# A change to a kernel

A Trainium2 kernel in Tile. Each change is traced through the code before it is run; then its result is given, and at the end why.

## The inputs

From the reference program:

~~~python
D_MODEL = 1024
BATCH = 1
SEQ = 256
DEPTH = 2
GRID_W = 64
CTX_LEN = 256
HEAD_DIM = 64
MIX_WIDTH = D_MODEL
A_HEADS = MIX_WIDTH // (2 * HEAD_DIM)
A_WIDTH = A_HEADS * HEAD_DIM
DECAY_LORA = 64
ICLR_LORA = 64
GATE_LORA = 128
B_HEADS = MIX_WIDTH // (2 * HEAD_DIM)
B_KV_HEADS = 2
WINDOW = 128
BLOCK = 128
C_HEADS = MIX_WIDTH // (2 * HEAD_DIM)
NA_KH = 8
NA_KW = 16
NA_QC = 16
NA_KC = 32
D_HEADS = MIX_WIDTH // (2 * HEAD_DIM)
D_KV_HEADS = 2
D_FF = 4 * D_MODEL
ROPE_BASE = 10000.0
NORM_EPS = 1e-6
GN_EPS = 64e-5
NEG_INF = -1e30
ATTN_SCALE = HEAD_DIM ** -0.5
N_EVEN = (DEPTH + 1) // 2
N_ODD = DEPTH // 2
A_IN = 3 * A_WIDTH + 2 * DECAY_LORA + 2 * ICLR_LORA + GATE_LORA
B_IN = (B_HEADS + 2 * B_KV_HEADS) * HEAD_DIM
C_IN = 3 * C_HEADS * HEAD_DIM
D_IN = (D_HEADS + 2 * D_KV_HEADS) * HEAD_DIM
EVEN_IN = A_IN + B_IN
ODD_IN = C_IN + D_IN
DEPTH_2 = 1
NSA_HEADS = 8
NSA_KV_GROUPS = 2
NSA_GROUP = NSA_HEADS // NSA_KV_GROUPS
NSA_HEAD_DIM = 64
ROPE_THETA = 500000.0
def setup_inputs(seed=0):
    out = dict(first_inputs(seed))
    for name, value in second_inputs(seed + 1).items():
        if name != "x":
            out[name + "_2"] = value
    return out
def setup_inputs(seed=0):
    import zlib
    import numpy as np
    out = dict(_drawn_inputs(seed))
    spreads = {}
    factors = {'a_w2': 8.0,
     'a_a0': 4.377,
     'a_gn_w': 3.195,
     'a_gn_b': 6.48,
     'b_sink': 8.0,
     'd_q_gain': 8.0,
     'd_k_gain': 8.0,
     'norm_mix_w_2': 4.207,
     'cmp_pe_k_2': 64.0,
     'cmp_pe_v_2': 64.0,
     'ret_gn_w_2': 8.0,
     'norm_ffn_w_2': 13.117,
     'ffn_conv_b_2': 26.881,
     'norm_final_w_2': 7.788,
     'c_rpb': 3.006}
    for name, (base, spread) in spreads.items():
        noise = np.random.default_rng([zlib.crc32(name.encode()), seed]).standard_normal(out[name].shape)
        drawn = base * np.exp(spread * noise) if base else spread * noise
        out[name] = jnp.asarray(drawn.astype(out[name].dtype))
    for name, factor in factors.items():
        out[name] = (out[name] * factor).astype(out[name].dtype)
    return out
~~~

## The kernel

This version passes the check below. Parts that the changes do not touch are left out, as marked.

~~~python
import math
from contextlib import ExitStack
import numpy as np
import concourse.bass as bass
import concourse.tile as tile
from concourse import mybir
from concourse._compat import with_exitstack
F32 = mybir.dt.float32
F32R = mybir.dt.float32r
AF = mybir.ActivationFunctionType
OP = mybir.AluOpType
AX = mybir.AxisListType
PSUM = bass.MemoryType.PSUM
NEG = -1e30
EPS = 1e-6
GN_EPS = 64e-5
CDEC = math.exp(-0.5)
def _const_tables():
# ... lines 19 to 49 left out
    on = (d < 16)[:, None]
# ... lines 51 to 76 left out
    ws = np.clip(qc - 8, 0, 48)
# ... lines 78 to 95 left out
_CGRP = {
    "c0": ["ident", "ones2", "hsel", "hsel2", "p_ax", "ax_cos", "ax_sin", "bandA", "bandB"],
    "c1": ["gm_f", "gm_b", "lv_f", "lv_b", "sc_f", "sc_b", "i64"],
# ... lines 99 to 101 left out
_COFF, _CSIZE = {}, {}
for _g, _names in _CGRP.items():
    _o = 0
    for _n in _names:
        _COFF[_n] = (_g, _o, _TAB[_n].shape[1])
        _o += _TAB[_n].shape[1]
    _CSIZE[_g] = _o
_PV = {}
_pvn = 0
for _n, _len in [
# ... lines 112 to 118 stand in the diff
    _PV[_n] = (_pvn, _len // 128)
    _pvn += _len // 128
_NPV = _pvn
@with_exitstack
def body(ctx: ExitStack, tc: tile.TileContext, A, out, dbg=None):
# ... lines 124 to 133 stand in the diff
        def take(name):
            b = banks[n[0] % len(banks)]
            n[0] += 1
            return psp.tile([128, 512], F32, name=name, tag=f"b{b}")
        return take
# ... lines 139 to 145 stand in the diff
    def load_const(g, pool):
        t_ = pool.tile([128, _CSIZE[g]], F32, name="cst_" + g)
        G.dma_start(t_, A["const_" + g])
# ... lines 149 to 158 stand in the diff
    neghalf = cp.tile([128, 16], F32, name="neghalf")
    G.memset(neghalf, -0.5)
    def rsqrt(x, scale, eps, n, name):
        r = sm.tile([128, n], F32, name=name, tag=f"rs{n}")
        G.tensor_scalar(r, x, scale, eps, op0=OP.mult, op1=OP.add)
# ... lines 164 to 172 stand in the diff
    def wchunk(W, r0, kt, c0, n):
        raw, _ = wraw(W, r0, kt, c0, n)
        hi = hl[0].tile([128, 1024], F32R, name="whi", tag="whi")
        lo = hl[0].tile([128, 1024], F32R, name="wlo", tag="wlo")
        tot = kt * n
        S.activation(hi[:, :tot], raw[:, :tot], AF.Copy)
        V.tensor_tensor(lo[:, :tot], raw[:, :tot], R(hi[:, :tot]), op=OP.subtract)
        r3 = lambda t_: t_[:, :tot].rearrange("p (k c) -> p k c", k=kt)
        return r3(hi), r3(lo)
    def wrows(W, r0, kt, c0, n=512):
        o = []
        for q in range(0, kt, 2):
            m = min(2, kt - q)
            h_, l_ = wchunk(W, r0 + q * 128, m, c0, n)
            o += [(h_[:, x, :], l_[:, x, :]) for x in range(m)]
        return o
    def mmW(p_, wh, wl, xh, xl, first, last):
        T.matmul(p_, wh, xh, start=first, stop=False)
        T.matmul(p_, wh, xl, start=False, stop=False)
        T.matmul(p_, wl, xh, start=False, stop=last)
    def mmX(p_, xh, xl, wh, wl, first, last):
# ... lines 194 to 200 stand in the diff
        while i < len(cols):
            take = [cols[i]]
            if i + 1 < len(cols) and cols[i + 1][0] == cols[i][0] + cols[i][1]:
                take.append(cols[i + 1])
            i += len(take)
# ... lines 206 to 212 stand in the diff
            for h in range(nh):
                a = lo_t + h * step
                for k0, (wh, wl) in chs:
                    o = 0
                    for (cc, w, tag), p_ in zip(take, pts):
                        for k in range(ks):
                            mmW(p_[:w, a - lo_t:a - lo_t + step], wh[:, k, o:o + w], wl[:, k, o:o + w],
                                xh[:, k0 + k, a:a + step], xl[:, k0 + k, a:a + step], k0 + k == 0, k0 + k == kt - 1)
                        o += w
            for (cc, w, tag), p_ in zip(take, pts):
                evac(tag, p_)
    def split(dst_h, dst_l, src):
        S.activation(dst_h, src, AF.Copy)
        V.tensor_tensor(dst_l, src, R(dst_h), op=OP.subtract)
    adaT = [cp.tile([128, 48, 2], F32, name=f"adaT{l}") for l in range(2)]
    sT = cp.tile([128, 8, 32], F32, name="sT")
    G.memset(sT, 0.0)
    for i, n in enumerate(("c", "c_ctx")):
        th = sm.tile([128, 8], F32, name="sth", tag="sth", bufs=1)
        S.activation(th, vec(n), AF.Tanh, scale=0.5)
# ... lines 233 to 242 stand in the diff
        r = sm.tile([128, 512], F32, name="adar", tag="junk4", bufs=1)
        S.activation(r, p_, AF.Copy)
        q_ = B_A("psA2")
        for b in range(4):
            T.transpose(q_[:, b * 128:(b + 1) * 128], r[:, b * 128:(b + 1) * 128], ident)
        a_ = sm.tile([128, 4, 2], F32, name="adas", tag="adas", bufs=2)
        V.tensor_reduce(a_, q_.rearrange("p (b g r) -> p b r g", b=4, g=4)[:, :, 0:2, :], axis=AX.X, op=OP.add)
        o, _w = _PV["b_ada"]
# ... lines 251 to 312 stand in the diff
        opened.append(cm)
        return cm, cm.__enter__()
    def cpool(*cms):
        for cm in cms:
            opened.remove(cm)
            cm.__exit__(None, None, None)
    def close_all():
# ... lines 320 to 349 stand in the diff
    lora = mix.tile([128, 3, 512], F32, name="lora")
    rkv = {}
    def pT_of(j):
        if j >= 12:
            return lora[:, j - 12, :]
        if j not in rkv:
            rkv[j] = mix.tile([128, 512], F32, name=f"rkv{j}", tag="rkv"[j // 4] + "T", bufs=4)
        return rkv[j]
    s3 = lambda ap: ap.rearrange("p (s t) -> p s t", s=2)
    def evac_a(j, p_):
        d_ = pT_of(j)
        S.activation(d_, p_, AF.Identity, scale=c0m[:, j:j + 1])
        V.scalar_tensor_tensor(s3(d_)[:, :, 1:256], s3(p_)[:, :, 0:255], vec("a_mu_prev", j, 1), s3(d_)[:, :, 1:256],
                               op0=OP.mult, op1=OP.add)
        V.scalar_tensor_tensor(s3(d_)[:, :, 0:255], s3(p_)[:, :, 1:256], vec("a_mu_next", j, 1), s3(d_)[:, :, 0:255],
                               op0=OP.mult, op1=OP.add)
        if j == 12:
            S.activation(d_, d_, AF.Tanh)
# ... lines 368 to 376 stand in the diff
        b_ = pool.tile([128, 256], F32, name="ropeb", tag="ropeb", bufs=2)
        V.tensor_tensor(b_, p_[:, :256], cst[sname], op=OP.mult)
        V.tensor_tensor(x, x, cst[cname], op=OP.mult)
        V.tensor_tensor(x, x, b_, op=OP.add)
    def v_rows(dst, src, n):
        p_ = B_P("psV")
        for i in range(n):
            T.transpose(p_[:, i * 128:(i + 1) * 128], src[:, i * 128:(i + 1) * 128], ident)
        S.activation(dst, p_[:, :n * 128].rearrange("p (i f) -> p i f", i=n), AF.Copy)
# ... lines 386 to 388 left out
    def evac_b(tag, p_):
        nm, t = tag
        if nm == "q":
            S.activation(qB[:, t, :], p_, AF.Copy, scale=0.125)
            rope_T(sm, qB[:, t, 256:512], "p_ax", "ax_cos", "ax_sin")
        elif nm == "k":
            S.activation(kB[:, 0, :], p_, AF.Copy)
            rope_T(sm, kB[:, 0, 256:512], "p_ax", "ax_cos", "ax_sin")
            swap_halves(kB[:, 1, :], kB[:, 0, :])
        else:
            v_ = sm.tile([128, 512], F32, name="vtmp", tag="junk4", bufs=1)
# ... lines 400 to 407 stand in the diff
        for pr in range(2):
            hs = heads[2 * pr:2 * pr + 2]
            pts, nm = [], sm.tile([128, 2], F32, name="nm", tag="nm")
            for x, hd in enumerate(hs):
                p_ = B_S("psS")
                pts.append(p_)
                for kap, o in kf(hd):
                    T.matmul(p_[:, o:o + kap.shape[-1]], qf(hd), kap, start=True, stop=flip is None)
                if flip is not None:
                    ap, o, n = flip(hd)
                    T.matmul(p_[:, o:o + n], cst["flip"], ap, start=False, stop=True)
                if bias is not None:
                    for ap, o, n in bias(hd):
# ... lines 421 to 428 left out
            for x, hd in enumerate(hs):
                sc = 1.0 if rq is None else rq(hs)[:, x:x + 1]
                S.activation(P[:, x, :], pts[x][:, :nk], AF.Exp, bias=nm[:, x:x + 1], scale=sc,
                             accum_out=sums[:, x:x + 1])
# ... lines 433 to 454 left out
        V.tensor_tensor(dst_l, ov, R(dst_h), op=OP.subtract)
    moB = [mob.tile([128, 4, 512], F32R, name=n) for n in ("moBh", "moBl")]
    nsink = cp.tile([128, 8], F32, name="nsink")
    G.dma_start(nsink, bass.AP(tensor=A["b_sink"].tensor, offset=A["b_sink"].offset, ap=[[0, 128], [1, 8]]))
    V.tensor_scalar(nsink, nsink, -1.0, None, op0=OP.mult)
    def b_attn():
        for seq in (0, 1):
            for i in range(2):
                for g in range(2):
                    tok = seq * 256 + i * 128
                    heads = [4 * g + x for x in range(4)]
                    qf = lambda hd: qB[64 * (hd % 2):64 * (hd % 2) + 64, hd // 2, tok:tok + 128]
                    def kf(hd):
                        t_ = kB[64 * (hd % 2):64 * (hd % 2) + 64, 0 if hd % 2 == g else 1, :]
                        return [(t_[:, 0:256], 0)] if seq == 0 else [(t_, 0)]
                    vf = lambda hd, j: vBn[:, j, g * 64:g * 64 + 64]
                    bias = None
                    if seq:
                        m_ = cst["bandA"] if i == 0 else cst["bandB"]
                        o = 256 + 128 if i == 0 else 256
                        bias = lambda hd: [(m_, o, 128)]
                    attn4(at, heads, qf, kf, vf, 512 if seq else 256,
                          moB[0][:, 2 * g:2 * g + 2, tok:tok + 128], moB[1][:, 2 * g:2 * g + 2, tok:tok + 128],
                          sink=lambda hs: nsink[:, hs[0]:hs[0] + 2], bias=bias)
# ... lines 479 to 490 stand in the diff
    hw0 = mix.tile([128, 8], F32, name="hw0")
    ha0 = mix.tile([128, 8], F32, name="ha0")
    hka = mix.tile([128, 4], F32, name="hka")
    hkb = mix.tile([128, 4], F32, name="hkb")
    V.tensor_scalar(hw0, vec("a_w0"), 0.5, None, op0=OP.mult)
    V.tensor_scalar(ha0, vec("a_a0"), 0.5, None, op0=OP.mult)
    V.tensor_scalar(hka, vec("a_k_a"), 0.5, None, op0=OP.mult)
# ... lines 498 to 500 left out
    def kappa(t):
        kk = kkt[t] = mix.tile([128, 512], F32, name=f"kk{t}", tag="kk", bufs=2)
        S.activation(kk, pT_of(4 + t), AF.Identity, scale=vec("a_k_k", t, 1))
        sq = rw.tile([128, 512], F32, name="sq", tag="sqk")
        V.tensor_tensor(sq, kk, kk, op=OP.mult)
# ... lines 506 to 512 left out
        p_ = B_PREP("psr")
# ... lines 514 to 517 left out
        p_ = B_PREP("psr")
        T.matmul(p_, cst["hsel2"][0:2, :], rnT, start=True, stop=True)
        V.tensor_tensor(kk, kk, p_, op=OP.mult)
# ... lines 521 to 524 left out
    for t_ in S0s:
# ... lines 526 to 530 left out
    for t_ in TPs + SPs:
# ... lines 532 to 536 left out
    def rwkv_par(n, t, d, s):
# ... lines 538 to 548 left out
        S.activation(sg, pw, AF.Tanh, scale=0.5, bias=hw0[:, col:col + 1])
        G.tensor_scalar(sg, sg, 1.0, 1.0, op0=OP.mult, op1=OP.add)
# ... lines 551 to 556 left out
        S.activation(E1, cs, AF.Exp, scale=-hc)
        lam = tl([128, 4], "lam", f"lam{y}")
        G.tensor_copy(lam, c4(E1)[:, :, 63 if d == 0 else 0])
        G.tensor_tensor(sg, cs, sg, op=OP.subtract)
        S.activation(sg, sg, AF.Exp, scale=-hc)
        S.activation(cs, cs, AF.Exp, scale=hc)
# ... lines 563 to 565 left out
        S.activation(ic, pa, AF.Tanh, scale=0.5, bias=ha0[:, col:col + 1])
# ... lines 567 to 574 left out
        G.tensor_scalar(b_, b_, 0.5, 0.0, op0=OP.mult, op1=OP.add)
# ... lines 576 to 604 left out
        p_ = pp("pbk")
# ... lines 606 to 612 left out
        p_ = pp("pkv")
# ... lines 614 to 637 left out
        G.tensor_tensor(f4(Sx), f4(GA), lvb(0), op=OP.mult)
# ... lines 639 to 675 left out
        a, s0 = (1, 0) if d == 0 else (0, 1)
# ... lines 677 to 680 left out
    def rwkv_rec(n, t, d, s, st):
# ... lines 682 to 684 left out
        order = [0, 1, 2, 3] if d == 0 else [3, 2, 1, 0]
# ... lines 686 to 703 left out
        for e in range(2):
            src = yp[0:64].rearrange("p (c e) h x -> p c e (h x)", e=2)[:, :, e, :]
            dst = yN[HF[e], 2 * s:2 * s + 2, :]
            if d == 0:
                S.activation(dst, src, AF.Copy)
            else:
                V.tensor_tensor(dst, dst, src, op=OP.add)
    def rwkv_out(t):
        y3 = yNt[t].rearrange("p i (h x) -> p (i h) x", h=2)
        yf = yNt[t].rearrange("p i x -> p (i x)")
        mu = sm.tile([128, 8], F32, name="mu", tag="mu")
        V.tensor_reduce(mu, y3, axis=AX.X, op=OP.add)
        V.tensor_scalar(mu, mu, 1.0 / 64, None, op0=OP.mult)
        V.tensor_tensor(y3, y3, mu[:, :, None].to_broadcast([128, 8, 64]), op=OP.subtract)
        sq = rw.tile([128, 512], F32, name="sqy", tag="sq")
        S.activation(sq, yf, AF.Square)
        va = sm.tile([128, 8], F32, name="va", tag="va")
# ... lines 721 to 733 stand in the diff
    moA = [mob.tile([128, 4, 512], F32R, name=n) for n in ("moAh", "moAl")]
    later = [(0, j) for j in range(4, 12)] + [(1, j) for j in range(12)]
    n = 0
    for t in range(4):
        if t == 0:
            kappa(0)
        for s in range(2):
            for d in range(2):
# ... lines 742 to 744 left out
                for a in later[len(later) * (n - 1) // 16:len(later) * n // 16]:
                    ada_chunk(*a)
# ... lines 747 to 751 left out
    cpool(cm_rw, cm_mix)
    if dbg == "mix0":
        for t in range(8):
            m_ = (moA if t < 4 else moB)[0]
            nc.sync.dma_start(out[0, 128 * (t % 2):128 * (t % 2) + 128, (t // 2) * 256:(t // 2) * 256 + 256],
                              R(m_[:, t % 4, 256:512]))
# ... lines 758 to 782 stand in the diff
        S.activation(hh, r_, AF.Square)
        G.tensor_tensor(r_, r_, r_, op=OP.mult)
        V.tensor_tensor(hl_, r_, R(hh), op=OP.subtract)
# ... lines 786 to 805 stand in the diff
        hl_ = ff.tile([128, 4, n], F32R, name="hlo", tag="hlo", bufs=2)
        gemm_T(A["w_ff1"][l], [(b * 512 + j * 128, 128, j) for j in range(4)], uh, ul,
               lambda j, p_: ff1_evac(ff, hh[:, j, :], hl_[:, j, :], p_[:, :n], n), halves=halves, toks=(0, n))
        return hh, hl_
    nxt = ff1_block(0, 0, 512, 2)
    for b in range(8):
# ... lines 812 to 814 left out
        ws = [wrows(A["w_ff2"][0], b * 512, 4, ch * 512) for ch in range(2)]
        for i in range(4):
            for ch in range(2):
                p_ = B_F2("pf2")
                for k in range(4):
                    mmX(p_, hh[:, k, i * 128:(i + 1) * 128], hlo[:, k, i * 128:(i + 1) * 128], *ws[ch][k], k == 0,
                        k == 3)
                a_ = acc[:, i, ch * 512:(ch + 1) * 512]
                if b == 0:
                    S.activation(a_, p_, AF.Copy)
                else:
# ... lines 826 to 836 stand in the diff
            nc.sync.dma_start(out[0, i * 128:(i + 1) * 128, :], h[2 + i])
        close_all()
        return
    cpool(cm_un)
    cm_mo, mop = opool("mo1", side="left")
    cm_mx, mx = opool("mx1", side="left")
    cm_at, at = opool("at1", side="right")
# ... lines 844 to 851 left out
    W_in = A["w_in_odd"][0]
    def rows_gemm(W, c0, n, tiles, evac):
        ws = wrows(W, 0, 8, c0, n)
# ... lines 855 to 859 left out
    gemm_T(W_in, [(512 + t * 128, 128, t) for t in range(4)], uh, ul, lambda t, p_: S.activation(kC[:, t, :], p_, AF.Copy),
           halves=2)
# ... lines 862 to 868 left out
    def c_attn(i, g):
# ... lines 870 to 877 left out
        half = lambda hd: slice(64 * (hd % 2), 64 * (hd % 2) + 64)
# ... lines 879 to 886 left out
    def evac_qd(t, p_):
# ... lines 888 to 890 left out
        s_ = B_P("pssq")
# ... lines 892 to 895 left out
    def evac_kvd(tag, p_):
# ... lines 897 to 904 left out
        s_ = B_P("pssk")
# ... lines 906 to 922 left out
    r_ = rsqrt(ssq.rearrange("p i x -> p (i x)"), 1.0, 64 * EPS, 16, "rq")
    V.tensor_copy(rqd.rearrange("p i x -> p (i x)"), r_)
    for i in range(2):
        for g in range(2):
            ts_ = slice(i * 128, (i + 1) * 128)
            half = lambda hd: slice(64 * (hd % 2), 64 * (hd % 2) + 64)
            attn4(at, [4 * g + x for x in range(4)], lambda hd: qD[half(hd), hd // 2, ts_],
                  lambda hd: [(kD[half(hd), 0 if hd % 2 == g else 1, :], 0)],
# ... lines 931 to 933 left out
    cpool(cm_at, cm_mx)
    cpool(cm_u)
    cm_u, up = opool("u2", side="right")
    cm_un, un = opool("un2", side="right")
# ... lines 938 to 951 stand in the diff
    nxt = ff1_block(1, 0, 256, 2)
    pacc = [[B_F4("pf4") for ch in range(2)] for i in range(2)]
    for b in range(8):
# ... lines 955 to 957 left out
        ws = [wrows(A["w_ff2"][1], b * 512, 4, ch * 512) for ch in range(2)]
        for i in range(2):
            for ch in range(2):
                for k in range(4):
                    mmX(pacc[i][ch], hh[:, k, tok(i)], hlo[:, k, tok(i)], *ws[ch][k], b == 0 and k == 0,
                        b == 7 and k == 3)
            if b == 7:
                post_norm_add(un, hx[i], pacc[i], grf, f"pf1{i}")
    cpool(cm_ff)
    if dbg == "x1":
        for i in range(2):
            nc.sync.dma_start(out[0, i * 128:(i + 1) * 128, :], hx[i])
# ... lines 970 to 977 stand in the diff
    oTh = ss_.tile([128, 4, 256], F32R, name="oTh")
    oTl = ss_.tile([128, 4, 256], F32R, name="oTl")
    cm_ns, ns = opool("ns", side="left")
    cm_at, at = opool("at2", side="right")
    W_in = A["w_in_2"][0]
# ... lines 983 to 987 left out
    G.memset(XC, 0.0)
# ... lines 989 to 1018 left out
        p_ = B_D("psg")
# ... lines 1020 to 1037 left out
    V.tensor_scalar(hq, hq, 0.044715, 1.0, op0=OP.mult, op1=OP.add)
    V.tensor_tensor(hq, hq, hx_, op=OP.mult)
    S.activation(hq, hq, AF.Tanh, scale=math.sqrt(2.0 / math.pi))
    V.scalar_tensor_tensor(hq, hq, 1.0, hx_, op0=OP.add, op1=OP.mult)
# ... lines 1042 to 1064 left out
    def n_attn(i):
# ... lines 1066 to 1075 left out
        V.tensor_reduce(mx_, Pc, axis=AX.X, op=OP.max)
# ... lines 1077 to 1079 left out
        V.tensor_reduce(su, Pc, axis=AX.X, op=OP.add)
# ... lines 1081 to 1088 left out
        for g in range(2):
            o_ = B_O("psO")
            for pr in range(2):
# ... lines 1092 to 1096 left out
                pts = []
                for x, hd in enumerate(hs):
# ... lines 1099 to 1103 left out
                    dg = pts[x][:, :, nk - 128:nk]
# ... lines 1105 to 1117 left out
                for x, hd in enumerate(hs):
                    tr = B_P("psP")
                    n_ = 0
# ... lines 1121 to 1126 left out
                    n_ = 0
                    for w in range(2):
                        for j in range(nt):
                            T.matmul(o_[64 * x:64 * x + 64, pr * 128:(pr + 1) * 128], vN[:, w, j, g * 64:g * 64 + 64],
                                     PT[:, n_ * 128:(n_ + 1) * 128], start=False, stop=w == 1 and j == nt - 1,
                                     skip_group_check=True)
# ... lines 1133 to 1142 left out
    V.tensor_scalar(hg, vec("ret_gn_w_2"), 0.5, None, op0=OP.mult)
# ... lines 1144 to 1148 left out
    for ch in range(2):
# ... lines 1150 to 1175 left out
    for hd in range(4):
        q_, k_ = qk[:, 0, hd, :], qk[:, 1, hd, :]
        PT = r2.tile([128, 2, 256], F32, name="PTr", tag="PTr", bufs=2)
        p_ = B_S("psSr")
# ... lines 1180 to 1184 left out
        p_ = B_P("pso")
# ... lines 1186 to 1192 left out
        V.tensor_reduce(mv, p3, axis=AX.X, op=OP.add)
        V.tensor_scalar(mv, mv, 1.0 / 256, None, op0=OP.mult)
        va = sm.tile([128, 2], F32, name="var", tag="nm")
        for i in range(2):
            o = oN[i][:, hd * 256:(hd + 1) * 256]
            V.tensor_scalar(o, p3[:, i, :], mv[:, i:i + 1], None, op0=OP.subtract)
            junk = sm.tile([128, 1024], mybir.dt.bfloat16, name="junk", tag="junk4", bufs=1)
# ... lines 1200 to 1204 left out
        p_ = B_S("psT")
        for e in range(2):
            for i in range(2):
                T.transpose(p_[:, e * 256 + i * 128:e * 256 + i * 128 + 128],
                            oN[i][:, hd * 256 + e * 128:hd * 256 + e * 128 + 128], ident)
        o_ = r2.tile([128, 512], F32, name="orr", tag="orr", bufs=2)
        V.tensor_tensor(o_, p_, sgr[:, 2 * hd:2 * hd + 2, :].rearrange("p a t -> p (a t)"), op=OP.mult)
        split(orh[:, 2 * hd:2 * hd + 2, :].rearrange("p a t -> p (a t)"),
              orl[:, 2 * hd:2 * hd + 2, :].rearrange("p a t -> p (a t)"), o_)
# ... lines 1214 to 1216 left out
    def evac_yb(j, p_):
        t_ = r2.tile([128, 256], F32, name="yb", tag="yb", bufs=2)
        V.tensor_tensor(t_, p_[:, :256], gm[:, j, :], op=OP.mult)
        V.tensor_tensor(t_, t_, accv(j), op=OP.add)
        split(mgh[:, j, :], mgl[:, j, :], t_)
    gemm_T(A["w_ret_branch_2"][0], [(j * 128, 128, j) for j in range(8)], orh, orl, evac_yb, toks=(0, 256))
    cpool(cm_r2, cm_u)
# ... lines 1224 to 1239 stand in the diff
        w_ = lambda j: vec("ffn_conv_w_2", j * 44 + c, 1)
        S.activation(dst, p_, AF.Identity, scale=w_(2), bias=vec("ffn_conv_b_2", c, 1))
        V.scalar_tensor_tensor(dst[:, 1:], p_[:, 0:255], w_(1), dst[:, 1:], op0=OP.mult, op1=OP.add)
        V.scalar_tensor_tensor(dst[:, 2:], p_[:, 0:254], w_(0), dst[:, 2:], op0=OP.mult, op1=OP.add)
    def up_pair(j0, hh, hlo, o):
        wg, wv = [[wchunk(W_up, k0 * 128, 4, c, 256) for k0 in (0, 4)] for c in (j0 * 128, 2816 + j0 * 128)]
        for j in range(2):
            p_ = B_D("psU")
            for q, w in enumerate((wg, wv)):
                for k in range(8):
                    wh, wl = w[k // 4]
                    mmW(p_[:, q * 256:(q + 1) * 256], wh[:, k % 4, j * 128:(j + 1) * 128],
                        wl[:, k % 4, j * 128:(j + 1) * 128], uh[:, k, :], ul[:, k, :], k == 0, k == 7)
# ... lines 1253 to 1268 left out
    for b in range(6):
# ... lines 1270 to 1273 left out
        ws = [wrows(W_dn, b * 512, nk, ch * 512) for ch in range(2)]
        for i in range(2):
            for ch in range(2):
                for k in range(nk):
                    mmX(pacc[i][ch], hh[:, k, tok(i)], hlo[:, k, tok(i)], *ws[ch][k], b == 0 and k == 0,
                        b == 5 and k == nk - 1)
    for i in range(2):
# ... lines 1281 to 1294 stand in the diff
        np.concatenate([np.asarray(inputs[n]).reshape(-1, 128).T if n not in ("d_q_gain", "d_k_gain")
                        else np.concatenate([np.asarray(inputs[n])] * 2, 1).reshape(-1, 128).T
                        for n in _PV], axis=1))
# ... lines 1298 to 1300 left out
def kernel(**inputs):
# ... lines 1302 to 1305 left out
    aps = {n: nc.dram_tensor(f"in_{n}_dram", a.shape, mybir.dt.from_np(a.dtype), kind="ExternalInput").ap()
# ... lines 1307 to 1312 left out
~~~

## The check

Each version is built for the chip and then run in the instruction-level simulator with its race detector on. The run must end, and the outputs must be finite and agree with the reference within bounds. A version can fail by a data race, a semaphore race, a deadlock, NaN or inf, wrong values, a read of memory that it has not written, or a refusal by the build. The simulator fills memory that was never written with NaN and refuses most reads of bytes that still belong to an earlier tile. Tile gives a tile its slot at its first write; tiles of one tag take their slots in the order in which the code first writes them, while other ready work may be reordered; a deadlock over slots is found when the kernel is built.

## Change 1, to the kernel above

~~~diff
--- before.py
+++ after.py
@@ -112,7 +112,7 @@
     ("b_ada", 2 * 6144), ("g_pre_mix", 2048), ("g_post_mix", 2048), ("g_pre_ff", 2048), ("g_post_ff", 2048),
     ("a_mu_prev", 1920), ("a_mu_next", 1920), ("a_w0", 1024), ("a_a0", 1024), ("a_k_k", 512), ("a_k_a", 512),
     ("a_r_k", 512), ("a_gn_w", 512), ("a_gn_b", 512), ("d_q_gain", 128), ("d_k_gain", 128),
-    ("norm_mix_w_2", 1024), ("norm_ffn_w_2", 1024), ("ret_gn_w_2", 1024),
+    ("ret_gn_w_2", 1024),
     ("ffn_conv_w_2", 3 * 5632), ("ffn_conv_b_2", 5632), ("c", 1024), ("c_ctx", 1024),
     ("cmp_pe_k_2", 2048), ("cmp_pe_v_2", 2048),
 ]:
@@ -124,10 +124,8 @@
     nc = tc.nc
     V, S, G, T = nc.vector, nc.scalar, nc.gpsimd, nc.tensor
     R = lambda ap: ap.bitcast(F32)
-    RAW = 3
     cp = ctx.enter_context(tc.tile_pool(name="cp", bufs=1))
     sm = ctx.enter_context(tc.tile_pool(name="sm", bufs=4))
-    rawp = ctx.enter_context(tc.tile_pool(name="rawp", bufs=RAW))
     psp = ctx.enter_context(tc.tile_pool(name="psp", bufs=1, space=PSUM))
     def ring(*banks):
         n = [0]
@@ -139,7 +137,8 @@
     B_D = ring(0, 1)
     B_S, B_P, B_O = ring(2, 3, 4), ring(5, 6), ring(7)
     B_N, B_A = ring(6, 7), ring(7)
-    B_O0, B_O1 = ring(0, 1, 2, 3), ring(4, 5)
+    B_O0, B_O1 = ring(0, 1, 2, 4), ring(5, 3)
+    B_6, B_H = ring(0, 1, 2, 3, 4, 5), ring(0, 1, 2, 3)
     B_F2, B_F4 = ring(2, 3, 4, 5), ring(2, 3, 4, 5)
     B_PREP, B_INV, B_REC = ring(0, 1, 2), (ring(3), ring(4), ring(5)), ring(6)
     cst = {}
@@ -149,10 +148,10 @@
         for n in _CGRP[g]:
             _, o, w = _COFF[n]
             cst[n] = t_[:, o:o + w]
+    pv = cp.tile([128, _NPV], F32, name="pv")
+    G.dma_start(pv, A["pvec"])
     load_const("c0", cp)
     ident = cst["ident"]
-    pv = cp.tile([128, _NPV], F32, name="pv")
-    G.dma_start(pv, A["pvec"])
     def vec(n, i=0, k=None):
         o, w = _PV[n]
         return pv[:, o + i:o + (w if k is None else i + k)]
@@ -164,9 +163,9 @@
         y = sm.tile([128, n], F32, name=name + "y", tag=f"rsy{n}")
         G.tensor_tensor(y, r, neghalf[:, :n], op=OP.pow)
         return y
-    hl = [None]
+    hl = [None, 3]
     def wraw(W, r0, kt, c0, n, name="raw"):
-        t_ = rawp.tile([128, 1024], F32, name=name, tag="raw")
+        t_ = hl[0].tile([128, 1024], F32, name=name, tag="raw", bufs=hl[1])
         v_ = t_[:, :kt * n].rearrange("p (k c) -> p k c", k=kt)
         nc.sync.dma_start(v_, W[r0:r0 + kt * 128, c0:c0 + n].rearrange("(k p) c -> p k c", p=128))
         return t_, v_
@@ -194,7 +193,7 @@
         T.matmul(p_, xh, wh, start=first, stop=False)
         T.matmul(p_, xh, wl, start=False, stop=False)
         T.matmul(p_, xl, wh, start=False, stop=last)
-    def gemm_T(W, cols, xh, xl, evac, halves=0, toks=(0, 512), kt=8, bank=None):
+    def gemm_T(W, cols, xh, xl, evac, halves=0, toks=(0, 512), kt=8):
         lo_t, hi_t = toks
         i = 0
         grp = 0
@@ -206,7 +205,7 @@
             n = sum(c[1] for c in take)
             ks = kt if kt * n <= 1024 else kt // 2
             chs = [(k0, wchunk(W, k0 * 128, ks, take[0][0], n)) for k0 in range(0, kt, ks)]
-            pts = [(bank or B_D)("psT") for _ in take]
+            pts = [(B_H if grp < halves else B_D)("psT") for _ in take]
             nh = 2 if grp < halves else 1
             grp += 1
             step = (hi_t - lo_t) // nh
@@ -233,10 +232,15 @@
         t2 = sm.tile([128, 8], F32, name="sth2", tag="sth2", bufs=1)
         V.scalar_tensor_tensor(t2, th, 1.0, vec(n), op0=OP.add, op1=OP.mult)
         V.tensor_scalar(sT[:, :, i], t2, 0.5, None, op0=OP.mult)
-    def ada_chunk(l, j):
+    def ada_chunk(l, j, pool=None):
         p_ = B_A("psA")
         for q in range(4):
-            _, w = wraw(A["w_ada"][l], q * 256, 2, j * 512, 512, name="wada")
+            if pool is None:
+                _, w = wraw(A["w_ada"][l], q * 256, 2, j * 512, 512, name="wada")
+            else:
+                w = pool.tile([128, 1024], F32, name="wada", tag="wada", bufs=4).rearrange("p (k c) -> p k c", k=2)
+                nc.sync.dma_start(w, A["w_ada"][l][q * 256:q * 256 + 256, j * 512:j * 512 + 512]
+                            .rearrange("(k p) c -> p k c", p=128))
             for k in range(2):
                 g = (2 * q + k) % 4
                 T.matmul(p_[32 * g:32 * g + 32, :], sT[:, 2 * q + k, :], w[:, k, :], start=q < 2, stop=q >= 2)
@@ -251,62 +255,78 @@
         o += l * 48 + j * 4
         V.tensor_tensor(adaT[l][:, 4 * j:4 * j + 4, :], a_, pv[:, o:o + 4][:, :, None].to_broadcast([128, 4, 2]),
                         op=OP.add)
-    def gain_vec(gname, l, part, who, name):
-        t_ = cp.tile([128, 8], F32, name=name)
-        V.scalar_tensor_tensor(t_, adaT[l][:, 8 * part:8 * part + 8, who], 1.0, vec(gname, 8 * l, 8), op0=OP.add,
-                               op1=OP.mult)
+    def gain_vec(gname, l, part, who, name, o=0, n=8):
+        t_ = cp.tile([128, n], F32, name=name)
+        V.scalar_tensor_tensor(t_, adaT[l][:, 8 * part + o:8 * part + o + n, who], 1.0, vec(gname, 8 * l + o, n),
+                               op0=OP.add, op1=OP.mult)
         return t_
-    def shift_vec(l, part, who):
-        return adaT[l][:, 8 * part:8 * part + 8, who]
-    def bcast_rows(pool, tvec, name, tag):
+    def bcast_rows(pool, tvec, name, tag, scale=1.0):
         o = pool.tile([128, 1024], F32, name=name, tag=tag)
         for h in range(2):
             p_ = B_N("psB")
             for j in range(4):
                 T.transpose(p_[:, j * 128:(j + 1) * 128], tvec[:, 4 * h + j:4 * h + j + 1].to_broadcast([128, 128]),
                             ident)
-            S.activation(o[:, h * 512:(h + 1) * 512], p_, AF.Copy)
+            S.activation(o[:, h * 512:(h + 1) * 512], p_, AF.Copy, scale=scale)
         return o
-    def gate_rows(pool, l, part, gname, who, name, tag="grow"):
+    def gain_rows(pool, gname, l, part, who, name, tag):
+        t_ = sm.tile([128, 8], F32, name="gt_" + name, tag="gt", bufs=2)
+        V.scalar_tensor_tensor(t_, adaT[l][:, 8 * part:8 * part + 8, who], 1.0, vec(gname, 8 * l, 8), op0=OP.add,
+                               op1=OP.mult)
+        return bcast_rows(pool, t_, "gr_" + name, tag)
+    def gate_rows(pool, l, part, gname, who, name, tag):
         t_ = sm.tile([128, 8], F32, name="gt_" + name, tag="gt", bufs=2)
         V.tensor_tensor(t_, adaT[l][:, 8 * part:8 * part + 8, who], vec(gname, 8 * l, 8), op=OP.mult)
-        return bcast_rows(pool, t_, "gr_" + name, tag)
-    def rstd_of(pieces, width, name):
+        return bcast_rows(pool, t_, "gr_" + name, tag, 32.0)
+    def shift_rows(l, part, who, name):
+        t_ = sm.tile([128, 8], F32, name="st_" + name, tag="gt", bufs=2)
+        V.tensor_copy(t_, adaT[l][:, 8 * part:8 * part + 8, who])
+        p_ = B_N("psSh")
+        T.transpose(p_[0:8, 0:128], t_, ident)
+        o = sm.tile([8, 128], F32, name="s8_" + name, tag=f"s8{who}", bufs=1)
+        V.tensor_copy(o, p_[0:8, 0:128])
+        return o
+    def rstd_of(pieces, name):
         ss = sm.tile([128, 2], F32, name="ss" + name, tag="ss")
         for i, ap in enumerate(pieces):
             junk = sm.tile([128, 1024], mybir.dt.bfloat16, name="junk", tag="junk4", bufs=1)
-            S.activation(junk[:, :ap.shape[-1]], ap, AF.Square, accum_out=ss[:, i:i + 1])
-        if len(pieces) == 2:
-            s1 = sm.tile([128, 1], F32, name="s1" + name, tag="s1")
-            G.tensor_tensor(s1, ss[:, 0:1], ss[:, 1:2], op=OP.add)
-        else:
-            s1 = ss[:, 0:1]
-        return rsqrt(s1, 1.0 / width, EPS, 1, "r" + name)
-    def norm_T(pool, h, gs, sh, uh, ul, name):
-        r = rstd_of([h], 1024, name)
-        xn = pool.tile([128, 1024], F32, name="xn" + name, tag="xn")
-        V.tensor_scalar(xn, h, r, None, op0=OP.mult)
-        u = pool.tile([128, 8, 128], F32, name="u" + name, tag="u")
+            S.activation(junk[:, :512], ap, AF.Square, accum_out=ss[:, i:i + 1])
+        q = sm.tile([128, 1], F32, name="q" + name, tag="rs1")
+        G.tensor_scalar(q, ss[:, 0:1], ss[:, 1:2], 1024 * EPS, op0=OP.add, op1=OP.add)
+        r = sm.tile([128, 1], F32, name="r" + name, tag="rsy1")
+        G.tensor_tensor(r, q, neghalf[:, :1], op=OP.pow)
+        return r
+    HS = (slice(0, 512), slice(512, 1024))
+    def diag_of(r, name):
+        d = sm.tile([128, 128], F32, name="dg" + name, tag="dg", bufs=2)
+        V.tensor_scalar(d, ident, r, 32.0, op0=OP.mult, op1=OP.mult)
+        return d
+    def norm_T(pool, h, grow, s8, uh, ul, name):
+        r = rstd_of([h[:, x] for x in HS], name)
+        gx = pool.tile([128, 1024], F32, name="gx" + name, tag="gx")
+        for x in HS:
+            V.tensor_tensor(gx[:, x], h[:, x], grow[:, x], op=OP.mult)
+        d = diag_of(r, name)
         for half in range(2):
             p_ = B_N("psN")
+            if s8 is not None:
+                for j in range(4):
+                    f = 4 * half + j
+                    T.matmul(p_[:, j * 128:(j + 1) * 128], s8, ident[0:8, f:f + 1].to_broadcast([8, 128]),
+                             start=j == 0, stop=False, skip_group_check=True)
             for j in range(4):
                 f = 4 * half + j
-                T.transpose(p_[:, j * 128:(j + 1) * 128], xn[:, f * 128:(f + 1) * 128], ident)
-            for j in range(4):
-                f = 4 * half + j
-                if sh is None:
-                    V.tensor_scalar(u[:, f, :], p_[:, j * 128:(j + 1) * 128], gs[:, f:f + 1], None, op0=OP.mult)
-                else:
-                    V.tensor_scalar(u[:, f, :], p_[:, j * 128:(j + 1) * 128], gs[:, f:f + 1], sh[:, f:f + 1],
-                                    op0=OP.mult, op1=OP.add)
-        split(uh, ul, u)
+                T.matmul(p_[:, j * 128:(j + 1) * 128], gx[:, f * 128:(f + 1) * 128], d, start=s8 is None, stop=True,
+                         skip_group_check=True)
+            fs = slice(4 * half, 4 * half + 4)
+            split(uh[:, fs, :], ul[:, fs, :], p_.rearrange("p (f t) -> p f t", f=4))
     def post_norm_add(pool, h, o_parts, grow, name):
-        r = rstd_of(o_parts, 1024, name)
+        r = rstd_of(o_parts, name)
         t_ = pool.tile([128, 1024], F32, name="pn" + name, tag="xn")
-        for i, ap in enumerate(o_parts):
-            s_ = slice(i * 512, (i + 1) * 512)
-            V.scalar_tensor_tensor(t_[:, s_], ap, r, grow[:, s_], op0=OP.mult, op1=OP.mult)
-            V.tensor_tensor(h[:, s_], h[:, s_], t_[:, s_], op=OP.add)
+        for x, ap in zip(HS, o_parts):
+            V.tensor_tensor(t_[:, x], ap, grow[:, x], op=OP.mult)
+        for x in HS:
+            V.scalar_tensor_tensor(h[:, x], t_[:, x], r, h[:, x], op0=OP.mult, op1=OP.add)
     opened = []
     def opool(name, bufs=1, side=None):
         cm = tc.tile_pool(name=name, bufs=bufs, side=side)
@@ -320,30 +340,48 @@
         cpool(*opened[::-1])
     LAT, CTX = 0, 1
     cm_mob, mob = opool("mob", side="left")
+    cm_hl, hl[0] = opool("hl0", bufs=2, side="left")
+    hl[1] = 3
     cm_mix, mix = opool("mixB", side="left")
     cm_u, up = opool("u0", bufs=1, side="left")
-    cm_hl, hl[0] = opool("hl0", bufs=2, side="right")
     cm_un, un = opool("un0", bufs=2, side="right")
     def hsrc(i):
         src = A["ctx"] if i < 2 else A["x"]
         return src[0, (i % 2) * 128:(i % 2) * 128 + 128, :]
-    h0 = []
+    tok = lambda i: slice(i * 128, (i + 1) * 128)
+    xT = un.tile([128, 8, 512], F32, name="xT", tag="xT", bufs=1)
     for i in range(4):
-        t_ = un.tile([128, 1024], F32, name=f"hin{i}", tag="hin")
-        nc.sync.dma_start(t_, hsrc(i))
-        h0.append(t_)
-    for j in range(4):
-        ada_chunk(0, j)
+        h_ = un.tile([128, 1024], F32, name=f"hin{i}", tag="hin", bufs=3)
+        nc.sync.dma_start(h_, hsrc(i))
+        d = diag_of(rstd_of([h_[:, x] for x in HS], f"a{i}"), f"a{i}")
+        for half in range(2):
+            p_ = B_6("psN")
+            for j in range(4):
+                f = 4 * half + j
+                T.matmul(p_[:, j * 128:(j + 1) * 128], h_[:, f * 128:(f + 1) * 128], d, start=True, stop=True)
+            o_ = xT[:, 4 * half:4 * half + 4, tok(i)]
+            pv_ = p_.rearrange("p (f t) -> p f t", f=4)
+            if half:
+                V.tensor_copy(o_, pv_)
+            else:
+                S.activation(o_, pv_, AF.Copy)
     uh = up.tile([128, 8, 512], F32R, name="uh", tag="uh")
     ul = up.tile([128, 8, 512], F32R, name="ul", tag="ul")
-    gs = {w: gain_vec("g_pre_mix", 0, 1, w, f"gs0{w}") for w in (LAT, CTX)}
-    for i in range(4):
-        w = CTX if i < 2 else LAT
-        norm_T(un, h0[i], gs[w], shift_vec(0, 0, w), uh[:, :, i * 128:(i + 1) * 128], ul[:, :, i * 128:(i + 1) * 128],
-               f"a{i}")
-    cpool(cm_un)
-    cm_attB, attB = opool("attB", side="left")
-    cm_at, at = opool("at0", side="right")
+    def modulated(kh):
+        gs = {w: gain_vec("g_pre_mix", 0, 1, w, f"gs0{w}{kh}", 4 * kh, 4) for w in (LAT, CTX)}
+        for j in range(4):
+            f = 4 * kh + j
+            u_ = un.tile([128, 512], F32, name="u_", tag="u_")
+            for w in (CTX, LAT):
+                c_ = slice(256 * (1 - w), 256 * (1 - w) + 256)
+                if (j + w) % 2:
+                    S.activation(u_[:, c_], xT[:, f, c_], AF.Identity, scale=gs[w][:, j:j + 1],
+                                 bias=adaT[0][:, f, w:w + 1])
+                else:
+                    V.tensor_scalar(u_[:, c_], xT[:, f, c_], gs[w][:, j:j + 1], adaT[0][:, f, w:w + 1], op0=OP.mult,
+                                    op1=OP.add)
+            S.activation(uh[:, f, :], u_, AF.Copy)
+            (G if j == 1 else V).tensor_tensor(ul[:, f, :], u_, R(uh[:, f, :]), op=OP.subtract)
     c0m = cp.tile([128, 15], F32, name="c0m")
     V.tensor_tensor(c0m, vec("a_mu_prev"), vec("a_mu_next"), op=OP.add)
     V.tensor_scalar(c0m, c0m, -1.0, 1.0, op0=OP.mult, op1=OP.add)
@@ -368,9 +406,6 @@
         if j == 14:
             S.activation(d_, d_, AF.Tanh, scale=0.5)
             V.tensor_scalar(d_, d_, 0.5, 0.5, op0=OP.mult, op1=OP.add)
-    qB = attB.tile([128, 4, 512], F32, name="qB")
-    kB = attB.tile([128, 2, 512], F32, name="kB")
-    vBn = attB.tile([128, 4, 128], F32, name="vBn")
     def rope_T(pool, x, pname, cname, sname):
         p_ = B_P("psR")
         T.matmul(p_[:, :256], cst[pname], x, start=True, stop=True)
@@ -400,8 +435,33 @@
             S.activation(v_, p_, AF.Copy)
             v_rows(vBn, v_, 4)
     W_in = A["w_in_even"][0]
-    gemm_T(W_in, [(1920 + t * 128, 128, ("q", t)) for t in range(4)] + [(2432, 128, ("k", 0)), (2560, 128, ("v", 0))],
-           uh, ul, evac_b, halves=1)
+    pts = {}
+    groups = ((2432, (("k", 0), ("v", 0))), (1920, (("q", 0), ("q", 1))), (2176, (("q", 2), ("q", 3))))
+    ada_chunk(0, 0, un)
+    ada_chunk(0, 2, un)
+    for kh in range(2):
+        modulated(kh)
+        ws = [wchunk(W_in, kh * 512, 4, c0, 256) for c0, _ in groups[:2]]
+        if kh == 0:
+            ada_chunk(0, 1, un)
+            ada_chunk(0, 3, un)
+        for pr, (c0, tags) in enumerate(groups):
+            wh, wl = ws[pr] if pr < 2 else wchunk(W_in, kh * 512, 4, c0, 256)
+            for x in range(2):
+                if kh == 0:
+                    pts[pr, x] = B_6("psT")
+                for k in range(4):
+                    mmW(pts[pr, x], wh[:, k, x * 128:(x + 1) * 128], wl[:, k, x * 128:(x + 1) * 128],
+                        uh[:, 4 * kh + k, :], ul[:, 4 * kh + k, :], kh + k == 0, kh == 1 and k == 3)
+    cpool(cm_un)
+    cm_attB, attB = opool("attB", side="left")
+    cm_at, at = opool("at0", side="right")
+    qB = attB.tile([128, 4, 512], F32, name="qB")
+    kB = attB.tile([128, 2, 512], F32, name="kB")
+    vBn = attB.tile([128, 4, 128], F32, name="vBn")
+    for pr in range(3):
+        for x in range(2):
+            evac_b(groups[pr][1][x], pts[pr, x])
     def attn4(pool, heads, qf, kf, vf, nk, dst_h, dst_l, sink=None, bias=None, rq=None, flip=None):
         nt = nk // 128
         o_ = B_O("psO")
@@ -479,12 +539,12 @@
     b_attn()
     proj_a = lambda js: gemm_T(W_in, [(j * 128, 128, j) for j in js], uh, ul, evac_a)
     proj_a((12, 13, 14) + tuple(x * 4 + t for t in range(4) for x in range(3)))
-    cpool(cm_at, cm_attB, cm_u, cm_hl)
+    cpool(cm_at, cm_attB, cm_u)
     cm_rw, rw = opool("rw", side="right")
-    load_const("c1", mix)
-    W2 = mix.tile([128, 512], F32, name="W2")
-    A2 = mix.tile([128, 512], F32, name="A2")
-    G2 = mix.tile([128, 512], F32, name="G2")
+    load_const("c1", rw)
+    W2 = rw.tile([128, 512], F32, name="W2")
+    A2 = rw.tile([128, 512], F32, name="A2")
+    G2 = rw.tile([128, 512], F32, name="G2")
     G.dma_start(W2, A["a_w2"][0].rearrange("d l c -> (d l) c"))
     G.dma_start(A2, A["a_a2"][0].rearrange("d l c -> (d l) c"))
     G.dma_start(G2, A["a_g2"][0])
@@ -721,13 +781,13 @@
         V.tensor_reduce(va, sq.rearrange("p (h x) -> p h x", h=8), axis=AX.X, op=OP.add)
         rs = rsqrt(va, 1.0 / 64, GN_EPS, 8, "gn")
         V.tensor_tensor(y3, y3, rs[:, :, None].to_broadcast([128, 8, 64]), op=OP.mult)
-        p_ = B_PREP("pyt")
+        p_ = B_A("pyt")
         for i in range(4):
             T.transpose(p_[:, i * 128:(i + 1) * 128], yNt[t][:, i, :], ident)
         o_ = rw.tile([128, 512], F32, name="ya", tag="sq")
         S.activation(o_, p_, AF.Identity, scale=vec("a_gn_w", t, 1), bias=vec("a_gn_b", t, 1))
         V.tensor_tensor(o_, o_, bvt[t], op=OP.add)
-        g_ = B_PREP("pg")
+        g_ = B_A("pg")
         T.matmul(g_, G2[:, t * 128:(t + 1) * 128], sgl, start=True, stop=True)
         V.tensor_tensor(o_, o_, g_, op=OP.mult)
         split(moA[0][:, t, :], moA[1][:, t, :], o_)
@@ -758,25 +818,25 @@
         close_all()
         return
     cm_res, res = opool("res", side="right")
-    cm_hl, hl[0] = opool("hl1", bufs=6, side="right")
+    cm_res, res = opool("res", side="right")
     cm_u, up = opool("u1", side="right")
     cm_un, un = opool("un1", side="right")
     h = [res.tile([128, 1024], F32, name=f"h{i}", tag=f"h{i}") for i in range(4)]
     for i in range(4):
         G.dma_start(h[i], hsrc(i))
-    def proj_rows(W, x_of, tiles, done):
-        first = {}
-        for ch in range(2):
-            ws = wrows(W, 0, 8, ch * 512)
+    def proj_rows(W, x_of, tiles, done, order=(0, 1, 2, 3)):
+        ps = {i: B_O0("pso") for i in tiles}
+        for n_, q in enumerate(order):
+            wh, wl = wchunk(W, q * 256, 2, 0, 512)
             for i in tiles:
-                p_ = (B_O0 if ch == 0 else B_O1)("pso")
-                for k in range(8):
-                    xh_, xl_ = x_of(k, i)
-                    mmX(p_, xh_, xl_, ws[k][0], ws[k][1], k == 0, k == 7)
-                if ch == 0:
-                    first[i] = p_
-                else:
-                    done(i, [first[i], p_])
+                for k in range(2):
+                    mmX(ps[i], *x_of(2 * q + k, i), wh[:, k, :], wl[:, k, :], n_ + k == 0, n_ == 3 and k == 1)
+        ws = wrows(W, 0, 8, 512)
+        for i in tiles:
+            p_ = B_O1("pso")
+            for k in range(8):
+                mmX(p_, *x_of(k, i), *ws[k], k == 0, k == 7)
+            done(i, [ps[i], p_])
     def ff1_evac(pool, hh, hl_, p_, n):
         r_ = pool.tile([128, n], F32, name="ffr", tag="ffr", bufs=2)
         S.activation(r_, p_, AF.Relu)
@@ -786,20 +846,22 @@
     def new_u():
         return (up.tile([128, 8, 512], F32R, name="uh", tag="uh"), up.tile([128, 8, 512], F32R, name="ul", tag="ul"))
     who = lambda i: CTX if i < 2 else LAT
-    gr = {w: gate_rows(un, 0, 2, "g_post_mix", w, f"m0{w}", tag=f"grow{w}") for w in (CTX, LAT)}
-    gs = {w: gain_vec("g_pre_ff", 0, 4, w, f"gs1{w}") for w in (LAT, CTX)}
+    gr = {w: gate_rows(un, 0, 2, "g_post_mix", w, f"m0{w}", f"grow{w}") for w in (CTX, LAT)}
+    gn = {w: gain_rows(un, "g_pre_ff", 0, 4, w, f"n0{w}", f"gain{w}") for w in (CTX, LAT)}
+    s8 = {w: shift_rows(0, 3, w, f"n0{w}") for w in (CTX, LAT)}
     uh, ul = new_u()
     def after_mix0(i, parts):
         post_norm_add(un, h[i], parts, gr[who(i)], f"pm0{i}")
-        norm_T(un, h[i], gs[who(i)], shift_vec(0, 3, who(i)), uh[:, :, i * 128:(i + 1) * 128],
-               ul[:, :, i * 128:(i + 1) * 128], f"f0{i}")
+        norm_T(un, h[i], gn[who(i)], s8[who(i)], uh[:, :, tok(i)], ul[:, :, tok(i)], f"f0{i}")
     def x_mix0(k, i):
         m_ = moA if k < 4 else moB
         return [m_[q][:, k % 4, i * 128:(i + 1) * 128] for q in range(2)]
-    proj_rows(A["w_out"][0], x_mix0, range(4), after_mix0)
-    cpool(cm_mob)
+    proj_rows(A["w_out"][0], x_mix0, range(4), after_mix0, (2, 3, 0, 1))
+    cpool(cm_hl, cm_mob)
+    cm_hl, hl[0] = opool("hl1", bufs=5, side="left")
+    hl[1] = 4
     cm_ff, ff = opool("ff0", side="left")
-    gr = {w: gate_rows(un, 0, 5, "g_post_ff", w, f"f0{w}", tag=f"grow{w}") for w in (CTX, LAT)}
+    gr = {w: gate_rows(un, 0, 5, "g_post_ff", w, f"f0{w}", f"grow{w}") for w in (CTX, LAT)}
     acc = ff.tile([128, 4, 1024], F32, name="acc")
     def ff1_block(l, b, n, halves):
         hh = ff.tile([128, 4, n], F32R, name="hh", tag="hh", bufs=2)
@@ -826,11 +888,11 @@
                     V.tensor_tensor(a_, a_, p_, op=OP.add)
             if b == 7:
                 post_norm_add(un, h[i], [acc[:, i, 0:512], acc[:, i, 512:1024]], gr[who(i)], f"pf0{i}")
-    gs = {w: gain_vec("g_pre_mix", 1, 1, w, f"gs2{w}") for w in (LAT, CTX)}
+    gn = {w: gain_rows(un, "g_pre_mix", 1, 1, w, f"n1{w}", f"gain{w}") for w in (CTX, LAT)}
+    s8 = {w: shift_rows(1, 0, w, f"n1{w}") for w in (CTX, LAT)}
     uh, ul = new_u()
     for i in range(4):
-        norm_T(un, h[i], gs[who(i)], shift_vec(1, 0, who(i)), uh[:, :, i * 128:(i + 1) * 128],
-               ul[:, :, i * 128:(i + 1) * 128], f"m1{i}")
+        norm_T(un, h[i], gn[who(i)], s8[who(i)], uh[:, :, tok(i)], ul[:, :, tok(i)], f"m1{i}")
     cpool(cm_ff)
     if dbg == "u1_lat":
         for i in range(2):
@@ -938,14 +1000,15 @@
     def new_u2():
         return (up.tile([128, 8, 256], F32R, name="uh", tag="uh"), up.tile([128, 8, 256], F32R, name="ul", tag="ul"))
     hx = h[2:4]
-    grm = gate_rows(un, 1, 2, "g_post_mix", LAT, "m1", tag="grow0")
-    grf = gate_rows(un, 1, 5, "g_post_ff", LAT, "f1", tag="grow1")
-    gsf = gain_vec("g_pre_ff", 1, 4, LAT, "gsf1")
+    grm = gate_rows(un, 1, 2, "g_post_mix", LAT, "m1", "grow0")
+    grf = gate_rows(un, 1, 5, "g_post_ff", LAT, "f1", "grow1")
+    gnf = gain_rows(un, "g_pre_ff", 1, 4, LAT, "n1f", "gain0")
+    s8f = shift_rows(1, 3, LAT, "n1f")
     uh, ul = new_u2()
     tok = lambda i: slice(i * 128, (i + 1) * 128)
     def after_mix1(i, parts):
         post_norm_add(un, hx[i], parts, grm, f"pm1{i}")
-        norm_T(un, hx[i], gsf, shift_vec(1, 3, LAT), uh[:, :, tok(i)], ul[:, :, tok(i)], f"f1{i}")
+        norm_T(un, hx[i], gnf, s8f, uh[:, :, tok(i)], ul[:, :, tok(i)], f"f1{i}")
     proj_rows(A["w_out"][1], lambda k, i: (moh[:, k, tok(i)], mol[:, k, tok(i)]), range(2), after_mix1)
     cpool(cm_mo)
     cm_ff, ff = opool("ff1", side="left")
@@ -970,8 +1033,13 @@
         close_all()
         return
     uh, ul = new_u2()
+    def drow(pool, n, name, tag):
+        t_ = pool.tile([128, 1024], F32, name=name, tag=tag)
+        G.dma_start(t_, bass.AP(tensor=A[n].tensor, offset=A[n].offset, ap=[[0, 128], [1, 1024]]))
+        return t_
+    gns = drow(res, "norm_mix_w_2", "gns", "h0")
     for i in range(2):
-        norm_T(un, hx[i], vec("norm_mix_w_2"), None, uh[:, :, tok(i)], ul[:, :, tok(i)], f"s0{i}")
+        norm_T(un, hx[i], gns, None, uh[:, :, tok(i)], ul[:, :, tok(i)], f"s0{i}")
     cpool(cm_un)
     cm_ss, ss_ = opool("ss", side="left")
     load_const("c3", ss_)
@@ -1224,16 +1292,15 @@
     cm_u, up = opool("u3", side="right")
     cm_un, un = opool("un3", side="right")
     uh, ul = new_u2()
+    gnf2 = drow(un, "norm_ffn_w_2", "gnf2", "gain0")
     def after_mix2(i, parts):
         for q in range(2):
             V.tensor_tensor(hx[i][:, q * 512:(q + 1) * 512], hx[i][:, q * 512:(q + 1) * 512], parts[q], op=OP.add)
-        norm_T(un, hx[i], vec("norm_ffn_w_2"), None, uh[:, :, tok(i)], ul[:, :, tok(i)], f"s1{i}")
+        norm_T(un, hx[i], gnf2, None, uh[:, :, tok(i)], ul[:, :, tok(i)], f"s1{i}")
     proj_rows(A["w_mix_out_2"][0], lambda k, i: (mgh[:, k, tok(i)], mgl[:, k, tok(i)]), range(2), after_mix2)
     cpool(cm_rt, cm_ss)
     cm_ff, ff = opool("ff2", side="left")
-    grow = res.tile([128, 1024], F32, name="growf", tag="h0")
-    nf = A["norm_final_w_2"]
-    G.dma_start(grow, bass.AP(tensor=nf.tensor, offset=nf.offset, ap=[[0, 128], [1, 1024]]))
+    grow = drow(res, "norm_final_w_2", "growf", "h0")
     pacc = [[B_F4("pf5") for ch in range(2)] for i in range(2)]
     W_up, W_dn = A["w_ffn_up_2"][0], A["w_ffn_down_2"][0]
     def conv(dst, p_, c):
@@ -1281,14 +1348,15 @@
         for ch in range(2):
             s_ = slice(ch * 512, (ch + 1) * 512)
             V.tensor_tensor(hx[i][:, s_], hx[i][:, s_], pacc[i][ch], op=OP.add)
-        r = rstd_of([hx[i]], 1024, f"fin{i}")
-        o_ = un.tile([128, 1024], F32, name=f"o{i}", tag="xn")
-        V.scalar_tensor_tensor(o_, hx[i], r, grow, op0=OP.mult, op1=OP.mult)
-        nc.sync.dma_start(out[0, tok(i), :], o_)
+        V.tensor_tensor(grow_ := un.tile([128, 1024], F32, name=f"o{i}", tag="gx"), hx[i], grow, op=OP.mult)
+        r = rstd_of([hx[i][:, x] for x in HS], f"fin{i}")
+        V.tensor_scalar(grow_, grow_, r, 32.0, op0=OP.mult, op1=OP.mult)
+        nc.sync.dma_start(out[0, tok(i), :], grow_)
     close_all()
 _INS = ["x", "ctx", "w_ada", "w_in_even", "w_in_odd", "w_out", "w_ff1", "w_ff2", "a_w2", "a_a2", "a_g2", "b_sink",
         "c_rpb", "w_in_2", "cmp_w1_k_2", "cmp_w2_k_2", "cmp_w1_v_2", "cmp_w2_v_2", "w_nsa_branch_2",
-        "w_ret_branch_2", "w_mix_out_2", "w_ffn_up_2", "w_ffn_down_2", "norm_final_w_2"]
+        "w_ret_branch_2", "w_mix_out_2", "w_ffn_up_2", "w_ffn_down_2", "norm_final_w_2",
+        "norm_mix_w_2", "norm_ffn_w_2"]
 def _arrays(inputs):
     a = {n: np.ascontiguousarray(inputs[n]) for n in _INS}
     a["pvec"] = np.ascontiguousarray(
~~~

### Trace

1. The hunks, in order.
- `_PV` loses `norm_mix_w_2` and `norm_ffn_w_2`; later offsets in `pv` shift.
- Pool `rawp` is removed.
- PSUM rings: `B_O0` = 0,1,2,4; `B_O1` = 5,3; new `B_6` = 0..5, `B_H` = 0..3.
- The `pv` DMA moves ahead of `load_const("c0", cp)`.
- `wraw` takes tag `raw` from `hl[0]` with `bufs=hl[1]`.
- `gemm_T` uses `B_H` while `grp < halves`.
- `ada_chunk` gains a pool argument, tag `wada`, 4 slots.
- New `gain_rows`, `shift_rows`, `diag_of`, `HS`; `rstd_of`, `norm_T`, `post_norm_add` are rewritten; `gate_rows` scales by 32.
- `hl0` (bufs 2, left) opens right after `mob`; `xT` and `modulated` replace the first norm.
- `qB`, `kB`, `vBn` move later; the first projection holds six `B_6` banks.
- `cm_hl` leaves the `cpool` before `rw`; `c1`, `W2`, `A2`, `G2` move to `rw`.
- `rwkv_out` uses `B_A` (bank 7).
- The line opening `hl1` (bufs 6) becomes a second `opool("res", ...)`; `proj_rows` is rewritten.
- `hl1` (bufs 5) opens after the first `proj_rows`.
- Later norms use `gain_rows`, `shift_rows`, `drow`; the final norm writes tag `gx`; `_INS` gains two names.

2. Scale of the norm. `q = ss0 + ss1 + 1024*EPS`, `r = q^-0.5`. The true rstd is (ss/1024 + EPS)^-0.5 = 32·r. Is the 32 restored everywhere? `diag_of` multiplies by `32.0`, `gate_rows` passes `32.0` into the rows used by `post_norm_add`, and the final norm has `r, 32.0`. `gain_rows` and `drow` carry no factor, as their consumers get it from `d` or the final line. All three uses balance.

3. Removed `_PV` names. Both are now read by `drow` from `A[n]`, and `_INS` lists them. `_arrays` builds `pvec` over `_PV`, so host and kernel offsets move together.

4. `norm_T` accumulation. With `s8`, the shift matmul j=0 has `start=j == 0`. The Trainium skill, PSUM — Partial Sum Buffer, states that a first matmul clears the bits of the whole bank over the quadrants it writes, and that later ones overwrite where the bit is clear and add where it is set. M = 128, so all four quadrants clear; j=1..3 overwrite columns 128..511. Then `start=s8 is None` is False and `gx`·`d` adds on. `out[m,n] = s8[f,m]`, the shift of feature f·128+m, since `s8` is the transpose of `t_`. With `s8` None every matmul starts and nothing accumulates, so cleared bits lose nothing. `split` reads PSUM once per VectorE instruction, which is legal.

5. First projection. `modulated(0)` needs `adaT[0]` columns 0..3 (shift) and 8..11 (gain, part 1): chunks 0 and 2, issued first. `modulated(1)` needs 4..7 and 12..15: chunks 1 and 3, issued in the `kh == 0` trip. `c_` puts CTX (w=1) at 0..255 and LAT at 256..511, matching `hsrc`. `whi` has 2 slots: groups 0 and 1 hold them, group 2 waits for group 0's matmuls, which need only `uh`, `ul` and banks. The eight `psN` takes use banks 0..5,0,1; `pts` then get 2,3,4,5,0,1, six distinct banks. `ada_chunk` uses bank 7, `evac_b` banks 5 and 6. Does `B_P` on bank 5 block? `pts[1,1]` is bank 5. `evac_b` k first calls `rope_T`, taking `B_P` index 0, bank 5, which `pts[1,1]` holds until its evacuation, written later in the loop.

6. Following that. Order: (k) ACT copy from bank 2; `rope_T` matmul into a new tile on tag `b5`; (v) ACT copy, `v_rows` on bank 6; (q0) copy, `rope_T` on bank 5 again; (q1) `S.activation(qB[:, 1, :], p_)` reads bank 5. That copy depends only on `pts[1,1]` and its own columns of `qB`, not on either rope. The task allows ready work to be reordered, so it can run first and free bank 5. The rope tiles on `b5` then follow in code order. No cycle forms here. The start index of `B_P` assumes no earlier use; none is printed.

7. The first `proj_rows`. The diff replaces the `hl1` line with a duplicate `res`, and `cm_hl` is closed only afterwards by `cpool(cm_hl, cm_mob)`. So `hl[0]` is still `hl0`, opened with `bufs=2`. `wchunk` allocates `whi` and `wlo` with no `bufs` of their own: two slots each.
- First part: chunks q = 2,3,0,1, each read by all four `ps[i]` (banks 0,1,2,4) before the next. Two slots suffice.
- Second part: `ws = wrows(W, 0, 8, 512)` runs q = 0,2,4,6, four chunks c0..c3, all of tag `whi`, all read by every tile i.

8. Slots by hand. c0 and c1 take the two slots. c2 needs c0 released, which requires the k=0,1 matmuls of i = 0,1,2,3. Banks from `B_O1`: i=0 bank 5, i=1 bank 3, i=2 bank 5, i=3 bank 3. Can i=2 start? Its tile needs tag `b5`, one slot in `psp`, held by i=0's `p_` until `done(0, [ps[0], p_])` reads it. That read follows i=0's matmuls k=0..7, and k=4,5 read c2. The chain: c2 waits on c0, c0 waits on i=2's k=0 matmul, which waits on i=0's bank, which waits on i=0's k=4 matmul, which waits on c2. No reordering breaks it; the cycle is of data and slots alone. The earlier code had 6 slots here, enough for four live chunks.

9. Anything met before? The duplicate `opool("res")` opens two pools of one name; whether the builder minds is not visible in printed lines, and the Trainium skill does not say. The first pool gets no tiles. Space during `rw`: `rawp` (12 KiB) is gone, `hl0` stays with 3×4 + 2×4 + 2×4 = 28 KiB, net +16 KiB per partition. The total cannot be formed, since most `rw` tiles lie in lines left out.

10. Remaining places. With `hl1` at 5 slots the FF loop makes four `wrows` chunks plus the prefetched `ff1_block` chunks; the order lies in lines 812 to 814, left out. The later `proj_rows` calls run two tiles on distinct `B_O1` banks with 5 slots against four chunks, free of the cycle. `drow(res, ..., "h0")` reuses the slot of `h[0]`, last read at `m1{i}`. `rwkv_out`: `pyt` is read by the `ya` activation before `pg` takes bank 7.

11. Weighing. The slot cycle of step 8 is certain on every schedule and follows from printed lines: two `whi` slots, four chunks, four tiles on two banks. A space or pool-name refusal is only possible and rests on unseen lines. The arithmetic checks out. The build should report a deadlock over slots in the first `proj_rows`.

Verdict before the run: it deadlocks (chance of passing: 4 in 100).

### Result

The version deadlocked.

~~~text
DeadlockException: Deadlock detected!
Tile gt_n11_9160 (needed by I-9161, InstTensorScalarPtr from kernel.py::274) is waiting for a slot of tag 'gt' of pool 'sm' (bufs=2); all of that tag's slots are held by gt_f00_6736, gt_f01_6721.
Tile whi_6403 (needed by I-6405, InstActivation from kernel.py::177) is waiting for a slot of tag 'whi' (without tag= or offset=, a tile's tag is its name) of pool 'hl0' (bufs=2); all of that tag's slots are held by whi_6391, whi_6397.
Tile gns_12987 (needed by I-12988, InstDMACopy from kernel.py::1038) is waiting for a slot of tag 'h0' of pool 'res' (bufs=1); all of that tag's slots are held by h0_6183.
Tile psN_6541 (needed by I-6542, InstMatmult from kernel.py::315) is waiting for a slot of tag 'b6' of pool 'psp' (bufs=1); all of that tag's slots are held by psN_6466.
Tile psN_6552 (needed by I-6553, InstMatmult from kernel.py::315) is waiting for a slot of tag 'b7' of pool 'psp' (bufs=1); all of that tag's slots are held by psN_6477.
Tile pso_6563 (needed by I-6564, InstMatmult from kernel.py::193) is waiting for a slot of tag 'b5' of pool 'psp' (bufs=1); all of that tag's slots are held by pso_6413.
Tile pso_6638 (needed by I-6639, InstMatmult from kernel.py::193) is waiting for a slot of tag 'b3' of pool 'psp' (bufs=1); all of that tag's slots are held by pso_6488.
If the tiles on a line above must be live at the same time, raise bufs= for their tag or give some of them another tag.
  line 1377, in kernel: with tile.TileContext(nc) as tc:
~~~

## Trying a fix

Step 8 found this cycle: `whi_6403` is c2, blocked by c0 and c1 (`whi_6391`, `whi_6397`) in `hl0`, while `pso_6563` waits on b5's `pso_6413`. Four live chunks are needed; the duplicate `res` line displaced their pool. Reopening it left, above `mob`, suits `cpool(cm_hl, cm_mob)`.

~~~diff
--- before.py
+++ after.py
@@ -819,5 +819,6 @@
         return
     cm_res, res = opool("res", side="right")
-    cm_res, res = opool("res", side="right")
+    cpool(cm_hl)
+    cm_hl, hl[0] = opool("hlo", bufs=6, side="left")
     cm_u, up = opool("u1", side="right")
     cm_un, un = opool("un1", side="right")
~~~

Six slots hold the four chunks of `wrows`, so i=0 finishes, frees bank 5, and i=2 follows. The pool takes 12 + 48 = 60 KiB; with `mob` at 32 that is 92, below the later 56 for `hl1` plus 52 for `ff0`, with the right side equal. `mixB` is closed, so `hl0` is on top when it closes. The remaining risks are the `rw` space, which rests on left-out lines, and a hidden value fault. Chance of passing: 83 in 100.

The patched version passed the check.

The run confirms that the slot deadlock is gone and that the space fits; it was not run on a chip. The patch cures the fault: four chunks can be live together. It gives up `hl0` lasting through the first `proj_rows`, so new chunks may wait for bytes that `hl0` used. The count of six, against the four needed, was not tested alone. Later `proj_rows` calls need no mending: two tiles, two banks, five slots.

## Why change 1 failed

The deciding rule comes from the code and the message: a tag needs as many slots as it has tiles that must be live together. Here that is every chunk of `wrows`, because each later row tile reads all of them again, and the two `B_O1` banks keep the third row tile from starting before the first has read them all. Before the change, the line that opened `hl1` with `bufs=6` gave this projection its room. The waits on the remaining tags likely stand behind the same cycle.

On a chip. The build stops while the instructions are being ordered, so no program exists and nothing reaches a chip.

The trace in hindsight. Steps 7 and 8 decided it, and they hold.

Step 6 rested on the builder reordering the q1 copy ahead of the rope matmul on `b5`. The patched version keeps those lines and passes, so that doubt is closed. Step 9 left two points open. The space during `rw` is settled, since the patched version leaves it as it was. The duplicate `opool("res")` is gone from the patched version; the failing build got past it to the ordering of instructions, so opening the pool was not refused. Step 10 left the five `hl1` slots in the FF loop to left-out lines, and the pass settles that too.

To carry over. When a change moves the opening of a pool or lowers its `bufs`, count for each later user how many tiles of a tag are reread across an outer loop. Compare that count with the slots, and check whether a ring of PSUM banks shorter than the loop makes a later trip wait on an earlier one.
